# A change to a kernel

A Trainium2 kernel in Tile for eight cores. Each change is traced through the code before it is run; then its result is given, and at the end why.

## The inputs

From the reference program:

~~~python
D_MODEL = 1024
BATCH = 1
SEQ = 512
DEPTH = 1
PLE_DIM = 256
MOBA_HEADS = 8
MOBA_HEAD_DIM = D_MODEL // 16
MOBA_WIDTH = MOBA_HEADS * MOBA_HEAD_DIM
MOBA_BLOCK = 256
MOBA_TOPK = 3
MOBA_Q_CHUNK = 64
RET_HEADS = 4
RET_HEAD_DIM = D_MODEL // 8
RET_WIDTH = RET_HEADS * RET_HEAD_DIM
RET_CHUNK = 256
MIX_WIDTH = MOBA_WIDTH + RET_WIDTH
IN_PROJ_WIDTH = 3 * MOBA_WIDTH + 4 * RET_WIDTH
SEQ_PAD_MULTIPLE = 256
D_FF = 2816
CONV_WIDTH = 3
RMS_EPS = 1e-6
GN_EPS = 1e-5
kernel_name = "hymba_moba_retnet_convffn_ple"
_drawn_inputs = setup_float32
def setup_float32(seed: int = 0) -> dict:
    key = jax.random.key(0)
    ks = jax.random.split(key, 17)
    f32 = jnp.float32
    def nrm(k, shape, scale):
        return jax.random.normal(k, shape, f32) * scale
    def gain(k, shape):
        return 1.0 + 0.02 * jax.random.normal(k, shape, f32)
    return {
        "x": nrm(ks[0], (BATCH, SEQ, D_MODEL), 1.0),
        "p": nrm(ks[1], (DEPTH, BATCH, SEQ, PLE_DIM), 1.0),
        "attn_norm": gain(ks[2], (DEPTH, D_MODEL)),
        "w_in": nrm(ks[3], (DEPTH, D_MODEL, IN_PROJ_WIDTH), D_MODEL ** -0.5),
        "ret_norm": gain(ks[4], (DEPTH, RET_WIDTH)),
        "w_out": nrm(ks[5], (DEPTH, MIX_WIDTH, D_MODEL), MIX_WIDTH ** -0.5),
        "ffn_norm": gain(ks[6], (DEPTH, D_MODEL)),
        "w_up": nrm(ks[7], (DEPTH, D_MODEL, D_FF), D_MODEL ** -0.5),
        "w_gate": nrm(ks[8], (DEPTH, D_MODEL, D_FF), D_MODEL ** -0.5),
        "conv_w": nrm(ks[9], (DEPTH, CONV_WIDTH, D_FF), CONV_WIDTH ** -0.5),
        "conv_b": nrm(ks[10], (DEPTH, D_FF), 0.01),
        "w_down": nrm(ks[11], (DEPTH, D_FF, D_MODEL), D_FF ** -0.5),
        "ple_norm": gain(ks[12], (DEPTH, D_MODEL)),
        "w_ple": nrm(ks[13], (DEPTH, PLE_DIM, D_MODEL), PLE_DIM ** -0.5),
        "w_ple_gate": nrm(ks[14], (DEPTH, D_MODEL, D_MODEL), D_MODEL ** -0.5),
        "final_norm": gain(ks[15], (D_MODEL,)),
    }
def setup_float32(seed=0):
    import zlib
    import numpy as np
    out = dict(_drawn_inputs(seed))
    spreads = {}
    factors = {'attn_norm': 3.098,
     'ret_norm': 7.192,
     'ffn_norm': 10.718,
     'conv_b': 31.787,
     'ple_norm': 200.0,
     'final_norm': 23.374,
     'p': 6.569,
     'w_ple': 6.536,
     'w_ple_gate': 8.0}
    for name, (base, spread) in spreads.items():
        noise = np.random.default_rng([zlib.crc32(name.encode()), seed]).standard_normal(out[name].shape)
        drawn = base * np.exp(spread * noise) if base else spread * noise
        out[name] = __import__('jax').numpy.asarray(drawn.astype(out[name].dtype))
    for name, factor in factors.items():
        out[name] = (out[name] * factor).astype(out[name].dtype)
    return out
def setup_inputs():
    return {k: jnp.asarray(v).astype(jnp.bfloat16) for k, v in setup_float32(0).items()}
~~~

## The kernel

This version passes the check below.

~~~python
import math
import numpy as np
from concourse import mybir, bass
ALL = ("core_a", "core_b", "hbm")
F32, F16, BF = mybir.dt.float32, mybir.dt.float16, mybir.dt.bfloat16
I32 = mybir.dt.int32
ACT = mybir.ActivationFunctionType
ALU = mybir.AluOpType
AX = mybir.AxisListType
ENG = mybir.EngineType
S, D, NC = 512, 1024, 8
NH = 2
T = S // NH
RC = T // NC
NR = NH * RC
FF = 2816 // NC
MT = ((0, 128), (128, 128), (256, 96))
GROUP = [list(range(8))]
def input_shard_spec():
    return {
        "w_out": (None, None, ALL),
        "w_up": (None, None, ALL),
        "w_gate": (None, None, ALL),
        "w_down": (None, ALL, None),
        "conv_w": (None, None, ALL),
        "conv_b": (None, ALL),
    }
def kernel(tc, ins, outs):
    nc = tc.nc
    V, A, G, PE, SP = nc.vector, nc.scalar, nc.gpsimd, nc.tensor, nc.sync
    out = outs[0]
    x = ins["x"][0]
    w_in = ins["w_in"][0]
    head = np.zeros((8, 128, 2), np.float32)
    for c in range(8):
        head[c, :, 0] = 2.0 ** -(c + 1)
        head[c, :, 1] = math.log1p(-(2.0 ** (-5 - c // 2)))
    head_d = nc.inline_tensor(head, name="head_consts")
    stack = []
    def enter(cm):
        stack.append(cm)
        return cm.__enter__()
    sb = enter(tc.tile_pool(name="sb", bufs=1))
    wk = enter(tc.tile_pool(name="wk", bufs=2))
    pq = enter(tc.tile_pool(name="pq", bufs=8, space=bass.MemoryType.PSUM))
    def psum(shape, dt=F32):
        return pq.tile(shape, dt, name="p")
    pid = SP.partition_id()
    enter(tc.manual_schedule(engines={ENG.PE, ENG.Activation, ENG.DVE, ENG.SP}))
    xx2 = [sb.tile([128, 2, D], BF, name=f"x{i}", tag=f"big{i}") for i in range(2)]
    xt = [xx2[i // 2][:, i % 2, :] for i in range(4)]
    A.preload_act_table_set("natural_log_exp_and_others")
    va = sb.tile([8, 128], BF, name="va")
    A.dma_start(out=va[:], in_=ins["attn_norm"][0].rearrange("(k p) -> k p", p=128))
    for i in range(4):
        (SP, A)[i // 2].dma_start(out=xt[i], in_=x[128 * i:128 * i + 128, :])
    vec = sb.tile([16, 128], BF, name="vec")
    headc = sb.tile([128, 2], F32, name="headc")
    SP.dma_start(out=headc[:], in_=head_d[bass.ds(pid, 1), :, :].rearrange("a p c -> (a p) c"))
    def wcols(dst, off, n):
        return SP.dma_start(out=dst, in_=w_in[:, bass.ds(off, n)].rearrange("(k p) c -> p k c", p=128))
    pair = (pid // 2) * 128
    own = pid * 64
    oth = (pid // 2) * 256 + 64 - pid * 64
    wmqk = sb.tile([128, 8, 128], BF, name="wmqk")
    wrqk = sb.tile([128, 8, 256], BF, name="wrqk")
    wv = sb.tile([128, 8, 256], BF, name="wv")
    wcols(wmqk[:, :, 0:64], own, 64)
    wcols(wmqk[:, :, 64:128], own + 512, 64)
    wcols(wrqk[:, :, 0:128], pair + 1536, 128)
    wcols(wrqk[:, :, 128:256], pair + 2048, 128)
    wcols(wv[:, :, 0:64], own + 1024, 64)
    wcols(wv[:, :, 64:128], own + 2560, 64)
    wcols(wv[:, :, 128:192], oth + 2560, 64)
    wcols(wv[:, :, 192:256], own + 3072, 64)
    gret = sb.tile([128, 1], BF, name="gret")
    SP.dma_start(out=gret[64:128, :], in_=ins["ret_norm"][0, bass.ds(own, 64)].rearrange("(p o) -> p o", o=1))
    fno = sb.tile([128, 1], BF, name="fno")
    SP.dma_start(out=fno[:], in_=ins["ffn_norm"][0, bass.ds(pid * 128, 128)].rearrange("(p o) -> p o", o=1))
    wo = sb.tile([128, 8, 128], BF, name="wo")
    for p0 in (0, 64):
        SP.dma_start(out=wo[p0:p0 + 64], in_=ins["w_out"][0, 8 * p0:8 * p0 + 512, :].rearrange("(r p) n -> p r n", p=64))
    xr = sb.tile([128, 4, 128], BF, name="xr")
    SP.dma_start(out=xr[:], in_=x[:, bass.ds(pid * 128, 128)].rearrange("(i p) c -> p i c", p=128))
    cvr = sb.tile([4, FF], BF, name="cvr")
    SP.dma_start(out=cvr[0:3, :], in_=ins["conv_w"][0])
    SP.dma_start(out=cvr[3:4, :], in_=ins["conv_b"][:, :])
    for j, src in enumerate((ins["ple_norm"][0], ins["final_norm"])):
        SP.dma_start(out=vec[8 * j:8 * j + 8, :], in_=src.rearrange("(k p) -> k p", p=128))
    wu = sb.tile([128, 8, FF], BF, name="wu")
    wg = sb.tile([128, 8, FF], BF, name="wg")
    for q in range(2):
        SP.dma_start(out=wu[:, 4 * q:4 * q + 4, :],
                     in_=ins["w_up"][0, 512 * q:512 * q + 512, :].rearrange("(k p) c -> p k c", p=128))
    def sp_after(anchor, **kw):
        d = SP.dma_start(**kw)
        tc.add_manual_dep(d.ins, anchor.ins.name,
                          mybir.DependencyInfo(mybir.DependencyClass.Sync, mybir.DependencyReason.DATA),
                          reason="load order")
    for q in range(2):
        SP.dma_start(out=wg[:, 4 * q:4 * q + 4, :],
                     in_=ins["w_gate"][0, 512 * q:512 * q + 512, :].rearrange("(k p) c -> p k c", p=128))
    wd = sb.tile([128, 3, D], BF, name="wd")
    po = sb.tile([NR, 256], BF, name="po")
    wp = sb.tile([128, 2, D], BF, name="wp")
    wpg = sb.tile([128, 8, D], BF, name="wpg")
    def load_wd(anchor):
        sp_after(anchor, out=wd[:, 0:2, :], in_=ins["w_down"][0, 0:256, :].rearrange("(k p) n -> p k n", p=128))
        sp_after(anchor, out=wd[0:96, 2, :], in_=ins["w_down"][0, 256:352, :])
    def load_wp(anchor):
        for h in range(NH):
            sp_after(anchor, out=po[RC * h:RC * h + RC, :], in_=ins["p"][0, 0, bass.ds(pid * RC + T * h, RC), :])
        sp_after(anchor, out=wp[:], in_=ins["w_ple"][0].rearrange("(k p) n -> p k n", p=128))
    def load_wpg(anchor, qs):
        for q in qs:
            sp_after(anchor, out=wpg[:, 2 * q:2 * q + 2, :],
                     in_=ins["w_ple_gate"][0, 256 * q:256 * q + 256, :].rearrange("(k p) n -> p k n", p=128))
    wrm = sb.tile([128, 512], BF, name="wrm")
    V.memset(wrm[:], 0.0)
    ones16 = sb.tile([128, 128], F16, name="ones16")
    V.memset(ones16[:], 1.0)
    id16 = sb.tile([128, 128], F16, name="id16")
    G.affine_select(id16[:], ones16[:], [[-1, 128]], ALU.is_equal, 0.0, base=0, channel_multiplier=1)
    idb = sb.tile([128, 128], BF, name="idb")
    V.tensor_copy(idb[:], id16[:])
    onesb = sb.tile([128, 128], BF, name="onesb")
    V.memset(onesb[:], 1.0)
    cst = sb.tile([128, 5], F32, name="cst")
    V.memset(cst[:, 0:1], 1e-6)
    V.memset(cst[:, 1:2], 1e-5)
    V.memset(cst[:, 2:3], -0.5 * math.log(128.0))
    V.memset(cst[:, 3:5], -0.5)
    eps6, eps5, lns = cst[:, 0:1], cst[:, 1:2], cst[:, 2:3]
    diff = sb.tile([128, 512], F32, name="diff", tag="big2")
    G.iota(diff[:], [[1, 512]], base=0, channel_multiplier=-1, allow_small_or_imprecise_dtypes=True)
    epsr = sb.tile([128, RC], BF, name="epsr")
    V.memset(epsr[:], 2.0 ** -17)
    onese = sb.tile([128, 128], F16, name="onese")
    V.memset(onese[:], 1e-6 * 2.0 ** 17 * D / 128)
    meanc = sb.tile([128, 2], F16, name="meanc")
    V.memset(meanc[:, 0:1], 1.0 / D)
    V.memset(meanc[:, 1:2], 1e-6 * 2.0 ** 17 / 128)
    def warm(n, cols=512):
        ps = psum([128, 512])
        for _ in range(n):
            PE.matmul(ps[:, 0:cols], wrm[:, 0:128], wrm[:, 0:cols], start=True, stop=True)
    gT = sb.tile([128, 32], F32, name="gT")
    dgf = sb.tile([128, 8, 128], F16, name="dgf")
    def load_gains():
        gps = psum([128, 8], BF)
        PE.transpose(gps[:], va[:], idb[0:8, 0:8])
        V.tensor_copy(gT[:, 0:8], gps[:])
    def load_gains2():
        gps = psum([128, 16], BF)
        PE.transpose(gps[:], vec[:], idb[0:16, 0:16])
        V.tensor_copy(gT[:, 16:32], gps[:])
    def final_gains(ms):
        for m in ms:
            V.tensor_scalar(dgf[:, m, :], id16[:], gT[:, 24 + m:25 + m], None, ALU.mult)
    def gbc(j, n=RC):
        return gT[:, 8 * j:8 * j + 8].unsqueeze(2).to_broadcast([128, 8, n])
    decay = sb.tile([128, 512], F32, name="decay")
    alibi = sb.tile([128, 512], F16, name="alibi")
    def tables_act():
        dect = sb.tile([128, 512], F32, name="dect", tag="big3")
        A.activation(dect[:], diff[:], ACT.Exp, scale=headc[:, 1:2], bias=lns)
        G.affine_select(decay[:], dect[:], [[1, 512]], ALU.is_ge, 0.0, base=0, channel_multiplier=-1)
    def tables_dve():
        alt = sb.tile([128, 512], F16, name="alt")
        V.tensor_scalar(alt[:], diff[:], -384.0, headc[:, 0:1], ALU.add, ALU.mult)
        G.affine_select(alibi[:], alt[:], [[-1, 512]], ALU.is_ge, -60000.0, base=384, channel_multiplier=1)
    cw = sb.tile([128, 3, 4], F32, name="cw")
    dgc = sb.tile([128, 3, 3, 128], F16, name="dgc")
    def conv_t():
        cps = psum([128, 3, 4], BF)
        for m, (c0, cn) in enumerate(MT):
            PE.transpose(cps[0:cn, m, :], cvr[:, c0:c0 + cn], idb[0:4, 0:4])
        return cps
    def conv_ev(cps):
        V.tensor_copy(cw[:, 0:2, :], cps[:, 0:2, :])
        V.tensor_copy(cw[0:96, 2, :], cps[0:96, 2, :])
    def conv_dg(m):
        cn = MT[m][1]
        for j in range(3):
            A.activation(dgc[0:cn, m, j, 0:cn], id16[0:cn, 0:cn], ACT.Copy, scale=cw[0:cn, m, j:j + 1])
    hT = sb.tile([128, 8, S], F16, name="hT")
    rs1 = sb.tile([128, 4], F32, name="rs1")
    ss1 = sb.tile([128, 4], F32, name="ss1")
    def norm_sq(i, eng):
        junk = wk.tile([128, D], BF, name="junk")
        if eng is A:
            A.activation(junk[:], xt[i], ACT.Square, scale=1.0 / 32, accum_out=ss1[:, i:i + 1])
        else:
            V.scalar_tensor_tensor(junk[:], xt[i], 1.0 / D, xt[i], ALU.mult, ALU.mult,
                                   accum_out=ss1[:, i:i + 1])
    def norm_rs(i):
        A.activation(rs1[:, i:i + 1], ss1[:, i:i + 1], ACT.Ln, bias=eps6)
        A.activation(rs1[:, i:i + 1], rs1[:, i:i + 1], ACT.Exp, scale=-0.5)
    nps = {}
    ndg = {}
    def norm_dg(i):
        dg = sb.tile([128, 128], F16, name=f"dg{i}")
        A.activation(dg[:], id16[:], ACT.Copy, scale=rs1[:, i:i + 1])
        ndg[i] = dg
    def norm_mm(i):
        dg = ndg[i]
        for kk in range(2):
            ps = psum([128, 4, 128])
            for k in range(4):
                kc = 4 * kk + k
                PE.matmul(ps[:, k, :], xt[i][:, 128 * kc:128 * kc + 128], dg[:], start=True, stop=True)
            nps[i, kk] = ps
    def norm_ev(i, kk, eng):
        ps = nps[i, kk]
        if eng is V:
            V.tensor_tensor(hT[:, 4 * kk:4 * kk + 4, 128 * i:128 * i + 128], ps[:],
                            gT[:, 4 * kk:4 * kk + 4].unsqueeze(2).to_broadcast([128, 4, 128]), ALU.mult)
        else:
            for k in range(4 * kk, 4 * kk + 4):
                A.activation(hT[:, k, 128 * i:128 * i + 128], ps[:, k - 4 * kk, :], ACT.Copy, scale=gT[:, k:k + 1])
    xrT = sb.tile([128, S], F32, name="xrT")
    peT = sb.tile([128, 8, NR], F32, name="peT")
    fnf = sb.tile([128, 1], F32, name="fnf")
    def own_cols():
        ps = psum([128, 4, 128], BF)
        for i in range(4):
            PE.transpose(ps[:, i, :], xr[:, i, :], idb[:])
        return ps
    def own_cols_ev(ps):
        V.tensor_copy(xrT[:], ps[:].rearrange("p i c -> p (i c)"))
        V.tensor_copy(fnf[:], fno[:])
    def ple_t():
        ps = psum([128, 2, NR], BF)
        for k in range(2):
            PE.transpose(ps[:, k, :], po[:, 128 * k:128 * k + 128], idb[0:NR, 0:NR])
        pT = sb.tile([128, 2, NR], BF, name="pT")
        V.tensor_copy(pT[:], ps[:])
        return pT
    def ple_part(pT):
        ps2 = psum([128, 8, NR])
        for m in range(8):
            for k in range(2):
                PE.matmul(ps2[:, m, :], wp[:, k, 128 * m:128 * m + 128], pT[:, k, :], start=(k == 0), stop=(k == 1))
        return ps2
    def ple_ev(ps2):
        A.activation(peT[:], ps2[:], ACT.Copy, scale=0.5)
    qT = sb.tile([64, S], F16, name="qT")
    kT = sb.tile([64, S], F16, name="kT")
    rqT = sb.tile([128, S], F16, name="rqT")
    rkT = sb.tile([128, S], F16, name="rkT")
    vvh = [sb.tile([128, 2, 192], F16, name=f"vv{h}") for h in range(NH)]
    vv = [vvh[i // 2][:, i % 2, :] for i in range(4)]
    def hs(h):
        return slice(T * h, T * h + T)
    pqk, pr_, = {}, {}
    def qk_mm(h, ks=range(8)):
        if ks[0] == 0:
            pqk[h] = psum([128, T])
        for k in ks:
            PE.matmul(pqk[h][:], wmqk[:, k, :], hT[:, k, hs(h)], start=(k == 0), stop=(k == 7))
    def qk_ev(h):
        A.activation(qT[:, hs(h)], pqk[h][0:64, :], ACT.Copy, scale=0.125)
        V.tensor_copy(kT[:, hs(h)], pqk[h][64:128, :])
    def r_mm(h, j, ks=range(8)):
        if ks[0] == 0:
            pr_[h, j] = psum([128, T])
        ps = pr_[h, j]
        for k in ks:
            PE.matmul(ps[:], wrqk[:, k, 128 * j:128 * j + 128], hT[:, k, hs(h)], start=(k == 0), stop=(k == 7))
    def r_ev(h, j, eng):
        dst = (rqT, rkT)[j]
        if eng is A:
            A.activation(dst[:, hs(h)], pr_[h, j][:], ACT.Copy)
        else:
            V.tensor_copy(dst[:, hs(h)], pr_[h, j][:])
    pvs, sgs = {}, {}
    def v_mm(h, iis=(0, 1)):
        if iis[0] == 0:
            pvs[h] = psum([128, 2, 256])
        ps = pvs[h]
        for ii in iis:
            i = 2 * h + ii
            for k in range(8):
                PE.matmul(ps[:, ii, :], hT[:, k, 128 * i:128 * i + 128], wv[:, k, :], start=(k == 0), stop=(k == 7))
    def v_ev(h):
        A.activation(vvh[h][:], pvs[h][:, :, 0:192], ACT.Copy)
    def g_act(h):
        e = sb.tile([128, 2, 64], F32, name=f"sge{h}")
        sgs[h] = e
        A.activation(e[:], pvs[h][:, :, 192:256], ACT.Exp, scale=-1.0)
        A.activation(e[:], e[:], ACT.Ln, bias=1.0)
        A.activation(e[:], e[:], ACT.Exp, scale=-1.0)
    def g_ev(h):
        V.tensor_tensor(sgs[h][:], sgs[h][:], pvs[h][:, :, 192:256], ALU.mult)
    mixT = [sb.tile([128, 8, RC], F16, name=f"mixT{h}") for h in range(NH)]
    def mixcols(h, p0, ii, n=128):
        return mixT[h][p0:p0 + 64].rearrange("p s r -> p (s r)")[:, 128 * ii:128 * ii + n]
    prs, dgl, ptp = {}, {}, {}
    scs, lls = {}, {}
    def sc_mm(i):
        n = 128 * (i + 1)
        sc = psum([128, 512])
        PE.matmul(sc[:, 0:n], id16[:], alibi[:, 384 - 128 * i:512], start=True, stop=False)
        PE.matmul(sc[:, 0:n], qT[:, 128 * i:128 * i + 128], kT[:, 0:n], start=False, stop=True)
        scs[i] = sc
    def sc_exp(i):
        n = 128 * (i + 1)
        sc = scs[i]
        nm = sb.tile([128, 1], F32, name=f"nm{i}")
        V.tensor_reduce(nm[:], sc[:, 0:n], AX.X, ALU.max, negate=True)
        pr = sb.tile([128, n], F16, name=f"pr{i}")
        l = sb.tile([128, 1], F32, name=f"l{i}")
        A.activation(pr[:], sc[:, 0:n], ACT.Exp, bias=nm[:], accum_out=l[:])
        prs[i], lls[i] = pr, l
    def sc_dg(i):
        rl = sb.tile([128, 1], F32, name=f"rl{i}")
        V.reciprocal(rl[:], lls[i][:])
        dg = sb.tile([128, 128], F16, name=f"dgl{i}")
        A.activation(dg[:], id16[:], ACT.Copy, scale=rl[:])
        dgl[i] = dg
    def moba_t(i, eng):
        n = 128 * (i + 1)
        pt = psum([128, 512])
        for j in range(i + 1):
            mm = PE.matmul(pt[:, 128 * j:128 * j + 128], prs[i][:, 128 * j:128 * j + 128], dgl[i][:], start=True, stop=True)
        pts = sb.tile([128, n], F16, name=f"pts{i}")
        if eng is A:
            A.activation(pts[:], pt[:, 0:n], ACT.Copy)
        else:
            V.tensor_copy(pts[:], pt[:, 0:n])
        ptp[i] = pts
        return mm
    mos = {}
    def mo_mm(h):
        o = psum([64, T])
        for ii in range(2):
            i = 2 * h + ii
            for j in range(i + 1):
                mm = PE.matmul(o[:, 128 * ii:128 * ii + 128], vv[j][:, 0:64], ptp[i][:, 128 * j:128 * j + 128],
                          start=(j == 0), stop=(j == i))
        mos[h] = o
        return mm
    def mo_ev(h):
        A.activation(mixcols(h, 0, 0, T), mos[h][:], ACT.Copy)
    stt = {}
    def ret_s(h):
        for j in range(2 * (h + 1)):
            q0 = max(T * h, 128 * j)
            w = T * h + T - q0
            ps = psum([128, T])
            PE.matmul(ps[:, 0:w], rkT[:, 128 * j:128 * j + 128], rqT[:, q0:q0 + w], start=True, stop=True)
            st = sb.tile([128, w], F16, name=f"st{h}{j}")
            stt[h, j] = (st, q0)
            V.tensor_tensor(st[:], ps[:, 0:w], decay[:, q0 - 128 * j:q0 - 128 * j + w], ALU.mult)
    ons = {}
    ops = {}
    def ret_o(h):
        o = psum([128, 2, 128])
        for ii in range(2):
            i = 2 * h + ii
            for j in range(i + 1):
                st, q0 = stt[h, j]
                c = 128 * i - q0
                PE.matmul(o[:, ii, :], st[:, c:c + 128], vv[j][:, 64:192], start=(j == 0), stop=(j == i))
        ops[h] = o
    gns = {}
    def ret_bn(h):
        o = ops[h]
        ba = wk.tile([128, 2, 2], F32, name="ba")
        bs = wk.tile([128, 2, 6], F32, name="bs")
        for ii in range(2):
            V.bn_stats(bs[:, ii, :], o[:, ii, :])
        for ii in range(2):
            V.bn_aggr(ba[:, ii, :], bs[:, ii, :])
        gns[h] = ba
    def ret_gn(h):
        o, ba = ops[h], gns[h]
        rs = wk.tile([128, 2], F32, name="grs")
        A.activation(rs[:], ba[:, :, 1], ACT.Ln, bias=eps5)
        A.activation(rs[:], rs[:], ACT.Exp, scale=-0.5)
        on = sb.tile([128, 2, 64], F32, name=f"on{h}")
        for ii in range(2):
            V.tensor_scalar(on[:, ii, :], o[:, ii, 0:64], ba[:, ii, 0:1], rs[:, ii:ii + 1], ALU.subtract, ALU.mult)
        og = sb.tile([128, 2, 64], F16, name=f"og{h}")
        V.tensor_tensor(og[:], on[:], sgs[h][:], ALU.mult)
        ons[h] = og
    def ret_t(h):
        tp = psum([128, T], F16)
        for ii in range(2):
            PE.transpose(tp[64:128, 128 * ii:128 * ii + 128], ons[h][:, ii, :], id16[:])
        return V.tensor_scalar(mixcols(h, 64, 0, T), tp[64:128, :], gretf[64:128, :], None, ALU.mult)
    def rsqrt_dve(ps, h):
        y = sb.tile([128, RC], F32, name=f"ny{h}")
        a = sb.tile([128, RC], F32, name=f"na{h}")
        yield y
        V.tensor_scalar(y[:].bitcast(I32), ps.bitcast(I32), -0.5, float(0x5F3759DF + (5 << 23)), ALU.mult, ALU.add)
        yield
        for _ in range(2):
            V.tensor_tensor(a[:], y[:], y[:], ALU.mult)
            yield
            V.scalar_tensor_tensor(a[:], a[:], -0.5 / D, ps, ALU.mult, ALU.mult)
            yield
            V.scalar_tensor_tensor(y[:], a[:], 1.5, y[:], ALU.add, ALU.mult)
            yield
    def bc(t):
        return t[:].unsqueeze(1).to_broadcast([128, 8, RC])
    def gather(dst, src, stream, **kw):
        with tc.collective(replica_groups=GROUP, shared_outs=[dst], sems=1, stream=stream) as cc:
            inc = cc.remote_dma_broadcast_einops(dst, src, remote_sem=cc.sems[0], **kw)
            cc.wait_inc(cc.sems[0], inc, acquire=[dst])
    hA, mixR = {}, {}
    x2o, rdg, part, rsb = {}, {}, {}, {}
    ssA = {}
    def attn_send(h):
        mixR[h] = sb.tile([128, 8, T], F16, name=f"mixR{h}")
        gather(mixR[h][:], mixT[h][:].rearrange("p s r -> p (s r)"), f"m{h}", repeat="R P F -> S P R F")
    pao, sqs = {}, {}
    def ao_mm(h):
        ps = psum([128, T])
        for r in range(8):
            mm = PE.matmul(ps[:], wo[:, r, :], mixR[h][:, r, :], start=(r == 0), stop=(r == 7))
        pao[h] = ps
        return mm
    def attn_out(h):
        x2 = sb.tile([128, T], F32, name=f"x2o{h}")
        x2o[h] = x2
        V.tensor_tensor(x2[:], pao[h][:], xrT[:, hs(h)], ALU.add)
        sq = wk.tile([128, T], BF, name="sqo")
        A.activation(sq[:], x2[:], ACT.Square)
        h2 = sb.tile([128, T], F16, name=f"h2{h}")
        V.tensor_scalar(h2[:], x2[:], fnf[:], None, ALU.mult)
        hA[h] = sb.tile([128, 8, T], F16, name=f"hA{h}")
        gather(hA[h][:], h2[:], f"g{h}", repeat="R P F -> S P R F")
        sqs[h] = sq
    def ao_ss(h):
        sq, x2 = sqs[h], x2o[h]
        ss = psum([128, 2])
        for t in range(2):
            PE.matmul(ss[:, t:t + 1], sq[:, 128 * t:128 * t + 128], onesb[:, 0:1], start=True, stop=True)
        so = sb.tile([128, 2], F32, name=f"so{h}")
        V.tensor_copy(so[:], ss[:])
        ssA[h] = sb.tile([128, 8, 2], F32, name=f"ssA{h}")
        gather(ssA[h][:], so[:], f"s{h}", repeat="R P F -> S P R F")
    def resid(h):
        x2 = x2o[h]
        p = sb.tile([128, 8 * 9 * RC], BF, name=f"part{h}", tag=f"big{h}")
        part[h] = (p[:, 0:8 * 5 * RC].rearrange("p (s m r) -> p s m r", s=8, m=5),
                   p[:, 8 * 5 * RC:].rearrange("p (s m r) -> p s m r", s=8, m=4))
        A.activation(part[h][0][:, :, 4, :].bitcast(F16), x2[:].rearrange("p (s r) -> p s r", s=8), ACT.Copy)
    def rows_dg(h):
        s2 = sb.tile([128, 2], F32, name=f"s2{h}")
        V.tensor_reduce(s2[:], ssA[h][:].rearrange("p r t -> p t r"), AX.X, ALU.add)
        G.tensor_scalar(s2[:], s2[:], 1.0 / D, 1e-6, ALU.mult, ALU.add)
        r2 = sb.tile([128, 2], F32, name=f"r2{h}")
        G.tensor_tensor(r2[:], s2[:], cst[:, 3:5], ALU.pow)
        rdg["r2", h] = r2
    def rows_dg2(h):
        r2 = rdg["r2", h]
        dg = sb.tile([128, 2, 128], F16, name=f"dgr{h}")
        for t in range(2):
            V.tensor_scalar(dg[:, t, :], id16[:], r2[:, t:t + 1], None, ALU.mult)
        rdg[h] = dg
    def rows_bc(h):
        ps = psum([128, T])
        PE.matmul(ps[:], ones16[:], rdg[h][:].rearrange("p t c -> p (t c)"), start=True, stop=True)
        rsb[h] = sb.tile([128, T], F32, name=f"rsb{h}")
        A.activation(rsb[h][:], ps[:], ACT.Copy)
    act, fps = {}, {}
    up = [sb.tile([128, S + 2], F16, name=f"u{m}") for m in range(3)]
    for m in range(3):
        G.memset(up[m][:, 0:2], 0.0)
    def ffn_mm(h, m, parts=(0, 1)):
        c0, cn = MT[m]
        if parts[0] == 0:
            fps[h, m] = psum([128, 2, T])
        ps, first = fps[h, m], None
        for j in parts:
            w = (wu, wg)[j]
            for k in range(8):
                mm = PE.matmul(ps[0:cn, j, :], w[:, k, c0:c0 + cn], hA[h][:, k, :], start=(k == 0), stop=(k == 7))
                first = first or mm
        return first
    fg, fc = {}, {}
    def act_u(h, m):
        cn, t = MT[m][1], T * h
        V.tensor_tensor(up[m][0:cn, t + 2:t + T + 2], fps[h, m][0:cn, 0, :], rsb[h][0:cn], ALU.mult)
    def act_g(h, m):
        cn = MT[m][1]
        gs = sb.tile([128, T], F16, name=f"gs{h}{m}", tag=f"gs{m}")
        V.tensor_tensor(gs[0:cn], fps[h, m][0:cn, 1, :], rsb[h][0:cn], ALU.mult)
        fg[h, m] = gs
    def conv_ve(h, m):
        cn, u, t = MT[m][1], up[m], T * h
        c = sb.tile([128, T], F32, name=f"cv{h}{m}", tag=f"cv{m}")
        A.activation(c[0:cn], u[0:cn, t + 2:t + T + 2], ACT.Identity, scale=cw[0:cn, m, 2:3], bias=cw[0:cn, m, 3:4])
        fc[h, m] = c
    def conv_ve2(h, m):
        cn, u, t, c = MT[m][1], up[m], T * h, fc[h, m]
        V.scalar_tensor_tensor(c[0:cn], u[0:cn, t + 1:t + T + 1], cw[0:cn, m, 1:2], c[0:cn], ALU.mult, ALU.add)
        V.scalar_tensor_tensor(c[0:cn], u[0:cn, t:t + T], cw[0:cn, m, 0:1], c[0:cn], ALU.mult, ALU.add)
        ge = sb.tile([128, T], F16, name=f"ge{h}{m}", tag=f"ge{m}")
        A.activation(ge[0:cn], c[0:cn], ACT.Gelu_apprx_tanh)
        fc[h, m] = ge
    def conv_pe(h, m):
        cn, t = MT[m][1], T * h
        cp = psum([128, T])
        for j in range(3):
            PE.matmul(cp[0:cn, :], dgc[0:cn, m, j, 0:cn], up[m][0:cn, t + j:t + j + T], start=(j == 0), stop=(j == 2))
        ge = sb.tile([128, T], F16, name=f"ge{h}{m}", tag=f"ge{m}")
        A.activation(ge[0:cn], cp[0:cn, :], ACT.Gelu_apprx_tanh, bias=cw[0:cn, m, 3:4])
        fc[h, m] = ge
    def act_c(h, m):
        c0, cn = MT[m]
        a = sb.tile([128, T], BF, name=f"act{h}{m}")
        act[h, m] = a
        V.tensor_tensor(a[0:cn], fc[h, m][0:cn], fg[h, m][0:cn], ALU.mult)
    def down(h, mp):
        ps = psum([128, 2, T])
        for j in range(2):
            m = 2 * mp + j
            for k, (c0, cn) in enumerate(MT):
                PE.matmul(ps[:, j, :], wd[0:cn, k, 128 * m:128 * m + 128], act[h, k][0:cn], start=(k == 0), stop=(k == 2))
        for j in range(2):
            m = 2 * mp + j
            dst = part[h][m // 4][:, :, m % 4, :]
            src = ps[:, j, :].rearrange("p (s r) -> p s r", s=8)
            if m == 7 or (h == 0 and m in (1, 4)):
                V.tensor_copy(dst, src)
            else:
                A.activation(dst, src, ACT.Copy)
    pdn = {}
    def down_a(mps):
        for mp in mps:
            pdn[mp] = psum([128, 2, T])
            for j in range(2):
                m = 2 * mp + j
                for k, (c0, cn) in enumerate(MT[:2]):
                    PE.matmul(pdn[mp][:, j, :], wd[0:cn, k, 128 * m:128 * m + 128], act[1, k][0:cn],
                              start=(j == 0 and k == 0), stop=False)
    def down_b(ms):
        for m in ms:
            mp, j = m // 2, m % 2
            PE.matmul(pdn[mp][:, j, :], wd[0:96, 2, 128 * m:128 * m + 128], act[1, 2][0:96], start=False, stop=(j == 1))
            if j == 0:
                continue
            dst = part[1][mp // 2][:, :, 2 * (mp % 2):2 * (mp % 2) + 2, :]
            src = pdn[mp][:].rearrange("p j (s r) -> p s j r", s=8)
            if mp % 2:
                A.activation(dst, src, ACT.Copy)
            else:
                V.tensor_copy(dst, src)
    ts = {}
    def tail_send(h, a):
        n = (5, 4)[a] * RC
        rcv = sb.tile([128, 8, n], BF, name=f"rcv{h}{a}")
        ts["rcv", h, a] = rcv
        gather(rcv[:], part[h][a].rearrange("p s m r -> p s (m r)"), f"r{h}{a}", rearrange="R P S F -> S P R F")
    def tail_acc(h):
        ac = [psum([128, 4, RC]) for _ in range(2)]
        for a in range(2):
            PE.matmul(ac[a][:], id16[:], ts["rcv", h, 0][:, 4 * a:4 * a + 4, 4 * RC:].bitcast(F16),
                      start=True, stop=False)
            for r in range(8):
                PE.matmul(ac[a][:], idb[:], ts["rcv", h, a][:, r, 0:4 * RC], start=False, stop=(r == 7))
        ts["x3", h] = ac
    def tail_x3(h):
        x3h = sb.tile([128, 8, RC], F16, name=f"x3h{h}")
        sq = wk.tile([128, 8, RC], BF, name="sq")
        gb = gbc(2)
        for a in range(2):
            m = slice(4 * a, 4 * a + 4)
            if a:
                A.activation(sq[:, m, :], ts["x3", h][a][:], ACT.Square)
            V.scalar_tensor_tensor(x3h[:, m, :], ts["x3", h][a][:], 1.0 / 16, gb[:, m, :], ALU.mult, ALU.mult)
            if not a:
                A.activation(sq[:, m, :], ts["x3", h][a][:], ACT.Square)
        ts["x3h", h], ts["sq3", h] = x3h, sq
    def tail_ss(h):
        ps = psum([128, RC])
        for m in range(8):
            PE.matmul(ps[:], onesb[:], ts["sq3", h][:, m, :], start=(m == 0), stop=False)
        PE.matmul(ps[:], onese[:], epsr[:], start=False, stop=True)
        ts["ssz", h] = ps
    def tail_zmm(h, ms):
        x3h = ts["x3h", h]
        for m in ms:
            if m % 4 == 0:
                ts["z", h, m // 4] = psum([128, 4, RC])
            z = ts["z", h, m // 4]
            for k in range(8):
                PE.matmul(z[:, m % 4, :], wpg[:, k, 128 * m:128 * m + 128], x3h[:, k, :],
                          start=(k == 0), stop=(k == 7))
    def tail_rs(h, n=7):
        if ("it", h) not in ts:
            ts["it", h] = rsqrt_dve(ts["ssz", h][:], h)
            ts["rsz", h] = next(ts["it", h])
        for _ in range(n):
            next(ts["it", h])
    for h in range(NH):
        ts["x4", h] = sb.tile([128, 8, RC], F32, name=f"x4{h}")
        ts["xh", h] = sb.tile([128, 8, RC], F16, name=f"xh{h}")
        ts["sq", h] = sb.tile([128, 8, RC], BF, name=f"sqy{h}")
    def tail_t(h, a):
        v = ts["x4", h][:, 4 * a:4 * a + 4, :]
        V.tensor_tensor(v, ts["z", h, a][:], ts["rsz", h][:].unsqueeze(1).to_broadcast([128, 4, RC]), ALU.mult)
        A.activation(v, v, ACT.Tanh, scale=8.0)
    def tail_g(h, a):
        v = ts["x4", h][:, 4 * a:4 * a + 4, :]
        V.scalar_tensor_tensor(v, v, 1.0, peT[:, 4 * a:4 * a + 4, RC * h:RC * h + RC], ALU.add, ALU.mult)
    def tail_add(h, a):
        m = slice(4 * a, 4 * a + 4)
        V.tensor_tensor(ts["xh", h][:, m, :], ts["x4", h][:, m, :], ts["x3", h][a][:], ALU.add)
        A.activation(ts["sq", h][:, m, :], ts["xh", h][:, m, :], ACT.Square)
    def tail_y(h):
        xh, sq = ts["xh", h], ts["sq", h]
        tp = [psum([RC, 4, 128]) for _ in range(2)]
        ss = psum([RC, 1])
        def tr(m):
            PE.matmul(tp[m // 4][:, m % 4, :], xh[:, m, :], dgf[:, m, :], start=True, stop=True)
        for m in range(4):
            tr(m)
        for m in range(8):
            PE.matmul(ss[:], sq[:, m, :], meanc[:, 0:1], start=(m == 0), stop=False)
        PE.matmul(ss[:], epsr[:], meanc[:, 1:2], start=False, stop=True)
        for m in range(4, 8):
            tr(m)
        ts["ssy", h], ts["tp", h] = ss, tp
    def tail_yrs(h):
        ss = ts["ssy", h]
        r = wk.tile([RC, 1], F32, name="nrr")
        t = wk.tile([RC, 1], F32, name="nr")
        V.tensor_copy(t[:], ss[:])
        G.tensor_tensor(r[:], t[:], cst[0:RC, 3:4], ALU.pow)
        ts["rs", h] = r
    def tail_out(h):
        tp, rs = ts["tp", h], ts["rs", h]
        y = sb.tile([RC, D], BF, name=f"y{h}", tag=f"big{2 + h}")
        y0 = tp[0][:].rearrange("p m c -> p (m c)")
        if h:
            V.tensor_scalar(y[:, 0:512], y0, rs[:], None, ALU.mult)
        else:
            A.activation(y[:, 0:512], y0, ACT.Copy, scale=rs[:])
        A.activation(y[:, 512:1024], tp[1][:].rearrange("p m c -> p (m c)"), ACT.Copy, scale=rs[:])
        yall = sb.tile([RC, 8, D], BF, name=f"yall{h}")
        rows = out[0, T * h:T * h + T, :].rearrange("(s r) n -> r s n", s=8)
        n = RC // (h + 1)
        for p0 in range(0, RC, n):
            gather(yall[p0:p0 + n], y[p0:p0 + n], f"y{h}{p0}", repeat="R P F -> S P R F")
        for p0 in range(0, RC, n):
            SP.dma_start(out=rows[p0:p0 + n], in_=yall[p0:p0 + n])
    warm(8)
    norm_sq(0, A)
    norm_sq(1, V)
    norm_rs(0)
    norm_dg(0)
    load_gains()
    norm_mm(0)
    norm_rs(1)
    norm_dg(1)
    warm(2)
    norm_mm(1)
    norm_ev(0, 0, V)
    norm_ev(0, 1, V)
    norm_ev(1, 0, V)
    norm_ev(1, 1, V)
    warm(1)
    norm_sq(2, A)
    norm_rs(2)
    norm_dg(2)
    norm_sq(3, A)
    tables_dve()
    qk_mm(0)
    qk_ev(0)
    norm_rs(3)
    norm_dg(3)
    r_mm(0, 0)
    tables_act()
    norm_mm(2)
    r_mm(0, 1)
    r_ev(0, 0, A)
    sc_mm(0)
    sc_mm(1)
    r_ev(0, 1, V)
    sc_exp(0)
    sc_exp(1)
    ret_s(0)
    norm_mm(3)
    sc_dg(0)
    sc_dg(1)
    norm_ev(2, 0, V)
    norm_ev(2, 1, V)
    norm_ev(3, 0, V)
    norm_ev(3, 1, A)
    v_mm(0)
    moba_t(0, V)
    moba_t(1, V)
    v_ev(0)
    g_act(0)
    qk_mm(1, range(0, 4))
    ret_o(0)
    mo_mm(0)
    qk_mm(1, range(4, 8))
    ocp = own_cols()
    ccp = conv_t()
    gretf = sb.tile([128, 1], F32, name="gretf")
    ret_bn(0)
    g_ev(0)
    ret_gn(0)
    mo_ev(0)
    qk_ev(1)
    r_mm(1, 0)
    conv_ev(ccp)
    V.tensor_copy(gretf[64:128, :], gret[64:128, :])
    mixed = ret_t(0)
    conv_dg(0)
    attn_send(0)
    load_wd(mixed)
    r_mm(1, 1)
    own_cols_ev(ocp)
    r_ev(1, 0, A)
    conv_dg(1)
    conv_dg(2)
    sc_mm(2)
    sc_mm(3)
    r_ev(1, 1, V)
    sc_exp(2)
    sc_exp(3)
    sc_dg(2)
    sc_dg(3)
    ao_mm(0)
    attn_out(0)
    ret_s(1)
    v_mm(1)
    ao_ss(0)
    v_ev(1)
    g_act(1)
    an = moba_t(2, V)
    load_wp(an)
    load_gains2()
    moba_t(3, A)
    ret_o(1)
    ret_bn(1)
    g_ev(1)
    rows_dg(0)
    ffn_mm(0, 0, (0,))
    mo_mm(1)
    ret_gn(1)
    mo_ev(1)
    A.preload_act_table_set("gelu_apprx_tanh_and_others")
    ret_t(1)
    attn_send(1)
    rows_dg2(0)
    ffn_mm(0, 0, (1,))
    resid(0)
    rows_bc(0)
    load_wpg(ffn_mm(0, 1), (0, 1))
    act_u(0, 0)
    act_g(0, 0)
    pT = ple_t()
    final_gains(range(0, 5))
    ao_mm(1)
    conv_pe(0, 0)
    act_u(0, 1)
    act_g(0, 1)
    final_gains(range(5, 8))
    attn_out(1)
    ffn_mm(0, 2, (0,))
    conv_pe(0, 1)
    ao_ss(1)
    ffn_mm(0, 2, (1,))
    act_c(0, 0)
    act_u(0, 2)
    act_g(0, 2)
    act_c(0, 1)
    pps = ple_part(pT)
    conv_pe(0, 2)
    rows_dg(1)
    act_c(0, 2)
    rows_dg2(1)
    ple_ev(pps)
    load_wpg(ffn_mm(1, 0), (2, 3))
    resid(1)
    rows_bc(1)
    down(0, 0)
    act_u(1, 0)
    conv_ve(1, 0)
    act_g(1, 0)
    down(0, 1)
    conv_ve2(1, 0)
    down(0, 2)
    act_c(1, 0)
    down(0, 3)
    act_c(1, 0)
    tail_send(0, 0)
    tail_send(0, 1)
    ffn_mm(1, 1)
    act_u(1, 1)
    act_g(1, 1)
    ffn_mm(1, 2, (0,))
    conv_pe(1, 1)
    ffn_mm(1, 2, (1,))
    act_c(1, 1)
    act_u(1, 2)
    act_g(1, 2)
    down_a((0, 1))
    conv_pe(1, 2)
    down_a((2, 3))
    act_c(1, 2)
    down_b(range(4))
    tail_send(1, 0)
    down_b(range(4, 8))
    tail_send(1, 1)
    tail_acc(0)
    tail_x3(0)
    tail_ss(0)
    tail_zmm(0, range(0, 4))
    tail_rs(0)
    tail_t(0, 0)
    tail_acc(1)
    tail_zmm(0, (4, 5))
    tail_x3(1)
    tail_ss(1)
    tail_zmm(0, (6, 7))
    tail_zmm(1, range(0, 8))
    tail_rs(1, 3)
    tail_t(0, 1)
    tail_rs(1, 1)
    tail_g(0, 0)
    tail_rs(1, 1)
    tail_g(0, 1)
    tail_rs(1, 1)
    tail_add(0, 0)
    tail_rs(1, 1)
    tail_add(0, 1)
    tail_t(1, 0)
    tail_t(1, 1)
    tail_y(0)
    tail_yrs(0)
    tail_g(1, 0)
    tail_g(1, 1)
    tail_add(1, 0)
    tail_add(1, 1)
    tail_out(0)
    tail_y(1)
    tail_yrs(1)
    tail_out(1)
    for cm in reversed(stack):
        cm.__exit__(None, None, None)
~~~

## The check

Each version is built for the chip and then run in the instruction-level simulator with its race detector on. The run must end, and the outputs must be finite and agree with the reference within bounds. A version can fail by a data race, a semaphore race, a deadlock, NaN or inf, wrong values, a read of memory that it has not written, or a refusal by the build. The simulator fills memory that was never written with NaN and refuses most reads of bytes that still belong to an earlier tile. Tile gives a tile its slot at its first write; tiles of one tag take their slots in the order in which the code first writes them, while other ready work may be reordered; a deadlock over slots is found when the kernel is built. The race detector takes semaphore waits and drains, with what follows from them, as order. Queue order serves between TensorE's matmuls and transposes, except in the row-tile case below; on another engine it does not order a compute instruction's write after an earlier compute instruction's read, whatever the distance. It also counts as data races, when nothing orders them, two engines on one PSUM bank and 32-partition quadrant, reads included; two matmuls from different row tiles of one tiling mode into one bank and quadrant; and two Pool instructions in which different Q7 cores both read or both write the same 16 partitions, the cores being counted from each operand's start partition. A wait on an engine's compute instruction covers its earlier compute instructions. Most reads of SBUF or PSUM bytes last written under another tensor's name are refused, padding included.

## Change 1, to the kernel above

~~~diff
--- before.py
+++ after.py
@@ -1,6 +1,7 @@
 import math
 import numpy as np
 from concourse import mybir, bass
+from concourse.libnrt import PhysicalAddress, get_dma_mask_from_physical, logical_to_physical_core_id
 ALL = ("core_a", "core_b", "hbm")
 F32, F16, BF = mybir.dt.float32, mybir.dt.float16, mybir.dt.bfloat16
 I32 = mybir.dt.int32
@@ -140,6 +141,9 @@
     meanc = sb.tile([128, 2], F16, name="meanc")
     V.memset(meanc[:, 0:1], 1.0 / D)
     V.memset(meanc[:, 1:2], 1e-6 * 2.0 ** 17 / 128)
+    yall = [sb.tile([RC, 8, D], BF, name=f"yall{h}") for h in range(NH)]
+    V.memset(yall[0][:].bitcast(F32), 0.0)
+    G.memset(yall[1][:].bitcast(F32), 0.0)
     def warm(n, cols=512):
         ps = psum([128, 512])
         for _ in range(n):
@@ -529,14 +533,15 @@
             else:
                 A.activation(dst, src, ACT.Copy)
     pdn = {}
-    def down_a(mps):
-        for mp in mps:
-            pdn[mp] = psum([128, 2, T])
+    def down_a(k):
+        cn = MT[k][1]
+        for mp in range(4):
+            if k == 0:
+                pdn[mp] = psum([128, 2, T])
             for j in range(2):
                 m = 2 * mp + j
-                for k, (c0, cn) in enumerate(MT[:2]):
-                    PE.matmul(pdn[mp][:, j, :], wd[0:cn, k, 128 * m:128 * m + 128], act[1, k][0:cn],
-                              start=(j == 0 and k == 0), stop=False)
+                PE.matmul(pdn[mp][:, j, :], wd[0:cn, k, 128 * m:128 * m + 128], act[1, k][0:cn],
+                          start=(j == 0 and k == 0), stop=False)
     def down_b(ms):
         for m in ms:
             mp, j = m // 2, m % 2
@@ -636,18 +641,27 @@
         tp, rs = ts["tp", h], ts["rs", h]
         y = sb.tile([RC, D], BF, name=f"y{h}", tag=f"big{2 + h}")
         y0 = tp[0][:].rearrange("p m c -> p (m c)")
-        if h:
-            V.tensor_scalar(y[:, 0:512], y0, rs[:], None, ALU.mult)
-        else:
-            A.activation(y[:, 0:512], y0, ACT.Copy, scale=rs[:])
+        V.tensor_scalar(y[:, 0:512], y0, rs[:], None, ALU.mult)
         A.activation(y[:, 512:1024], tp[1][:].rearrange("p m c -> p (m c)"), ACT.Copy, scale=rs[:])
-        yall = sb.tile([RC, 8, D], BF, name=f"yall{h}")
+        to_rank0(h, y)
+    def to_rank0(h, y):
         rows = out[0, T * h:T * h + T, :].rearrange("(s r) n -> r s n", s=8)
-        n = RC // (h + 1)
-        for p0 in range(0, RC, n):
-            gather(yall[p0:p0 + n], y[p0:p0 + n], f"y{h}{p0}", repeat="R P F -> S P R F")
-        for p0 in range(0, RC, n):
-            SP.dma_start(out=rows[p0:p0 + n], in_=yall[p0:p0 + n])
+        dst = yall[h]
+        with tc.collective(replica_groups=GROUP, shared_outs=[dst[:]], sems=1, stream=f"y{h}") as cc:
+            for arm in tc.SwitchCoreId([ENG.Pool]):
+                rank = arm.logical % 8
+                base = arm.logical - rank
+                phys = [logical_to_physical_core_id(base + r, arm.node_id_4) for r in range(8)]
+                if rank:
+                    pa = PhysicalAddress.from_phys(phys[0], node_id=arm.node_id_4)
+                    cc.remote_dma(dst[:, rank, :], y[:], remote_sem=cc.sems[0], pid=pa.pnc, routing_id=pa.rid,
+                                  dma_engine_mask=get_dma_mask_from_physical(phys[rank], phys[0]))
+                else:
+                    inc = sum(get_dma_mask_from_physical(phys[r], phys[0]).bit_count() for r in range(1, 8))
+                    cc.wait_entry_barrier(synchronizes=[dst[:]])
+                    cc.wait_inc(cc.sems[0], inc, acquire=[dst[:]])
+        SP.dma_start(out=rows[:, 0, :], in_=y[:])
+        SP.dma_start(out=rows[:, 1:8, :], in_=dst[:, 1:8, :])
     warm(8)
     norm_sq(0, A)
     norm_sq(1, V)
@@ -714,7 +728,7 @@
     mixed = ret_t(0)
     conv_dg(0)
     attn_send(0)
-    load_wd(mixed)
+    load_wp(mixed)
     r_mm(1, 1)
     own_cols_ev(ocp)
     r_ev(1, 0, A)
@@ -735,50 +749,49 @@
     v_ev(1)
     g_act(1)
     an = moba_t(2, V)
-    load_wp(an)
+    load_wd(an)
+    pT = ple_t()
     load_gains2()
     moba_t(3, A)
     ret_o(1)
     ret_bn(1)
     g_ev(1)
     rows_dg(0)
+    pps = ple_part(pT)
     ffn_mm(0, 0, (0,))
     mo_mm(1)
     ret_gn(1)
     mo_ev(1)
     A.preload_act_table_set("gelu_apprx_tanh_and_others")
+    ffn_mm(0, 0, (1,))
     ret_t(1)
     attn_send(1)
     rows_dg2(0)
-    ffn_mm(0, 0, (1,))
+    ple_ev(pps)
     resid(0)
     rows_bc(0)
-    load_wpg(ffn_mm(0, 1), (0, 1))
+    load_wpg(ffn_mm(0, 1), (0,))
     act_u(0, 0)
+    conv_ve(0, 0)
     act_g(0, 0)
-    pT = ple_t()
-    final_gains(range(0, 5))
     ao_mm(1)
-    conv_pe(0, 0)
     act_u(0, 1)
+    conv_ve(0, 1)
+    conv_ve2(0, 0)
+    attn_out(1)
+    ffn_mm(0, 2)
     act_g(0, 1)
-    final_gains(range(5, 8))
-    attn_out(1)
-    ffn_mm(0, 2, (0,))
-    conv_pe(0, 1)
+    act_c(0, 0)
     ao_ss(1)
-    ffn_mm(0, 2, (1,))
-    act_c(0, 0)
     act_u(0, 2)
+    conv_ve2(0, 1)
+    conv_pe(0, 2)
     act_g(0, 2)
     act_c(0, 1)
-    pps = ple_part(pT)
-    conv_pe(0, 2)
     rows_dg(1)
     act_c(0, 2)
     rows_dg2(1)
-    ple_ev(pps)
-    load_wpg(ffn_mm(1, 0), (2, 3))
+    load_wpg(ffn_mm(1, 0), (1, 2, 3))
     resid(1)
     rows_bc(1)
     down(0, 0)
@@ -791,20 +804,21 @@
     act_c(1, 0)
     down(0, 3)
     act_c(1, 0)
+    final_gains(range(0, 8))
     tail_send(0, 0)
     tail_send(0, 1)
     ffn_mm(1, 1)
     act_u(1, 1)
+    conv_ve(1, 1)
+    ffn_mm(1, 2)
+    act_u(1, 2)
+    conv_ve2(1, 1)
+    down_a(0)
+    conv_pe(1, 2)
     act_g(1, 1)
-    ffn_mm(1, 2, (0,))
-    conv_pe(1, 1)
-    ffn_mm(1, 2, (1,))
     act_c(1, 1)
-    act_u(1, 2)
     act_g(1, 2)
-    down_a((0, 1))
-    conv_pe(1, 2)
-    down_a((2, 3))
+    down_a(1)
     act_c(1, 2)
     down_b(range(4))
     tail_send(1, 0)
~~~

### Trace

1. The hunks, in order.
- Import: three routing helpers.
- Constants: `yall` becomes two early tiles [32, 8, 1024] bf16, zeroed on VectorE (`yall[0]`) and Pool (`yall[1]`).
- `down_a(k)`: loop order over the four `pdn` PSUM banks changes.
- `tail_out`: y's left half always goes to VectorE; the broadcast is replaced by `to_rank0`, with one remote semaphore per half and two output DMAs.
- First order hunk: `load_wp(mixed)` replaces `load_wd(mixed)`.
- Second: `load_wd(an)`; `ple_t`, `ple_part` and `ple_ev` move earlier; `conv_ve`/`conv_ve2` replace `conv_pe` for (0,0) and (0,1), using tags `cv0`, `cv1`, `ge0`, `ge1`; the `wpg` loads are split 1+3.
- Third: `final_gains` moves later; the second-half FFN is reordered with `down_a(0)` and `down_a(1)`.

2. Space. `yall` existed under the same two names, 8·1024·2 = 16384 bytes each, so it adds nothing. New is tag `cv1`, 256·4 = 1024 bytes. `cv0` existed through `conv_ve(1, 0)`. A rough sum of the tiles gives about 192 KiB against about 208 KiB, so growth of 1 KiB is harmless.

3. The memsets. `yall[h][:].bitcast(F32)` is [32, 8, 512] fp32, which covers all 16384 bytes under the tile's own name. Both are SBUF writes, legal on VectorE and Pool. Every core therefore has written bytes behind `in_=dst[:, 1:8, :]`, so no NaN is read on cores 1–7, where nothing arrives.

4. `down_a`: does the new loop break accumulation? Bank mp is [128, 2, 256] fp32 = 2048 bytes. For k=0, mp=0: j=0 has `start=True` and clears the written bits of the bank; j=1 has start False and finds its columns clear, so it overwrites. mp=1..3 do the same in their own banks. For k=1, all eight matmuls add. `down_b` adds k=2 and stops at j=1. The Trainium skill's PSUM page describes exactly this idiom: one first flag per bank, with groups on disjoint columns. No second start hits a bank, so the sums are right.

5. Does `down_a(0)` have its operands? `act[1, 0]` comes from the `act_c(1, 0)` calls before `tail_send(0, 0)`. `down_a(1)` needs `act[1, 1]`, from `act_c(1, 1)`, listed before it. `down_b` needs `act[1, 2]`, from `act_c(1, 2)`, also before. `wd` is loaded under `load_wd(an)` before the first `down(0, 0)`. Closed by that order.

6. PSUM slots, eight in all. At `ple_part`: `ops[1]` and `pps`, with `pvs[1]` freed by `g_ev(1)`. Then `fps[0,0]` and `mos[1]` make four. `ret_t(1)`, `rows_bc(0)` and `fps[0,1]` follow after `ple_ev` has freed `pps`. Next are `pao[1]`, `fps[0,2]`, `ss` and the `conv_pe(0, 2)` tile; `act_g(0, 0)` is listed before `ao_mm(1)` and frees `fps[0,0]`. At the fullest new place, `fps[1,1]`, `fps[1,2]`, four `pdn` and the `conv_pe(1, 2)` tile make seven. Each release stands in program text before any allocation needing it, so the manual order has no slot cycle. The tail's own allocations are untouched.

7. The new convolution path, (0,0) first. `act_u(0, 0)` writes `up[0]` columns 2..257. `conv_ve` reads 2..257, and `conv_ve2` reads 1..256 and 0..255. Columns 0..1 come from `G.memset(up[m][:, 0:2], 0.0)`. `fc[0,0]` is first `c`, then replaced by `ge`; `act_c(0, 0)` comes after `conv_ve2(0, 0)` and `act_g(0, 0)`. For (0,1): `conv_ve`, `conv_ve2`, `act_g`, then `act_c`. For (1,1): `act_u`, `conv_ve`, `conv_ve2`, `act_g`, `act_c`; its columns 256 and 257 were written by `act_u(0, 1)`. All three taps and the bias are present, so values equal the matmul form.

8. Tag reuse. `cv0` serves (0,0), last read by its Gelu, then (1,0). `cv1` serves (0,1), then (1,1). `ge1` of (0,1) is read by `act_c(0, 1)`, well before `conv_ve2(1, 1)`. `gs1` is likewise read before `act_g(1, 1)`. The cross-engine order VectorE → ScalarE → VectorE is the listed order each time, so no engine waits on something behind itself.

9. Moved loads. `ple_t` reads `po`, and `ple_part` reads `wp`; both loads are now anchored on `mixed`, an instruction long before. `load_wd(an)` follows on SP, and its anchor `moba_t(2, V)` precedes `ple_t`, so TensorE waiting on `po` cannot hold it up. `final_gains` reads `gT[:, 24:32]`, written by `load_gains2()`, and `dgf` is read only in `tail_y`. The `wpg` quarters 0 and 1..3 still cover all eight k before `tail_zmm`.

10. `tail_out`: VectorE reads `tp[0]` and ScalarE `tp[1]`, two different banks. `rs` is a [32, 1] fp32 scalar operand in SBUF. Both are legal, and the two halves of `y` are disjoint.

11. `to_rank0`, data. The senders are ranks 1..7. Rank 1 sends `y` [32, 1024] into `dst[:, 1, :]` on rank 0, rank 4 into slot 4, rank 7 into slot 7. Slot 0 comes from rank 0's own `y`. `tail_send` gave slice s to core s, so `(s r)` rows match. Rank 0's output is complete. Cores 1–7 would write their own rows at s=0 and zeros elsewhere. Whether the check reads only rank 0's output is not printed; the zero fill and the name fit a rank-0 output, and eight copies of one output would otherwise fail as F.

12. `to_rank0`, counts. The Trainium skill's DMA page says each participating engine posts +1, all sixteen for an ordinary SWDGE copy; for a masked remote copy it does not say. The sender passes `get_dma_mask_from_physical(phys[rank], phys[0])`, and rank 0 sums `bit_count()` of the same function over r = 1..7. The two sides use identical arguments, so if a masked engine posts one, the wait equals the total and only all seven arrivals meet it. One semaphore per half on its own stream keeps halves from mixing.

13. Can a remote write beat rank 0's memset or the final read? The read follows `cc.wait_inc(cc.sems[0], inc, acquire=[dst[:]])`. The memset is a tracked write to `dst`, named in `shared_outs`, and rank 0 has `cc.wait_entry_barrier(synchronizes=[dst[:]])`; peers wait for a collective's ready signals. How the senders' arm performs that wait is unseen.

14. Hang across cores? Rank 0's Pool may sit in the h=0 switch before `tail_yrs(1)`. Senders' h=0 data needs their own `tail_y(0)` and `tail_yrs(0)` and earlier collectives, not rank 0's `tail_yrs(1)`. No cycle appears.

15. Weighing. Every local reorder closes with a printed producer before its reader, PSUM peaks at seven in the new part, and the accumulation order is sound. The riskiest new access is the remote write into `dst[:, rank, :]`, whose arrivals are covered on the receiving side by `wait_inc` with matching masks. What remains is unseen: which cores' outputs are compared (F), and the sender's barrier (B). The forecast is a pass.

Verdict before the run: it passes the check (chance of passing: 75 in 100).

### Result

The version passed the check.

## Why change 1 passed

A near version read memory that it had not written, or went out of bounds:

~~~text
concourse.bass_interp.WorkerFailure: Worker process crashed during simulation: 2 (exit code 1), 3 (exit code 1), 4 (exit code 1), 5 (exit code 1), 6 (exit code 1), 7 (exit code 1), 8 (exit code 1)
Worker 2 raised RuntimeError: Attempt to read data for sbuf tensor yall0_1277 (id: 180) accessed memory that's uninitialized
(The other workers' errors are in this exception's `raised`, and on stderr.)
~~~

From that version to this one:

~~~diff
--- before.py
+++ after.py
@@ -142,4 +142,7 @@
     V.memset(meanc[:, 0:1], 1.0 / D)
     V.memset(meanc[:, 1:2], 1e-6 * 2.0 ** 17 / 128)
+    yall = [sb.tile([RC, 8, D], BF, name=f"yall{h}") for h in range(NH)]
+    V.memset(yall[0][:].bitcast(F32), 0.0)
+    G.memset(yall[1][:].bitcast(F32), 0.0)
     def warm(n, cols=512):
         ps = psum([128, 512])
@@ -644,5 +647,5 @@
     def to_rank0(h, y):
         rows = out[0, T * h:T * h + T, :].rearrange("(s r) n -> r s n", s=8)
-        dst = sb.tile([RC, 8, D], BF, name=f"yall{h}")
+        dst = yall[h]
         with tc.collective(replica_groups=GROUP, shared_outs=[dst[:]], sems=1, stream=f"y{h}") as cc:
             for arm in tc.SwitchCoreId([ENG.Pool]):
~~~

The risky place is the output read `SP.dma_start(out=rows[:, 1:8, :], in_=dst[:, 1:8, :])`, which all eight cores execute after the join. Only the rank 0 arm announces arrivals; in the other arms a core sends `y` away and nothing lands in its own `dst`. A wait cannot supply those bytes on ranks 1 to 7, so only a local write can.

That write is `V.memset(yall[0][:].bitcast(F32), 0.0)` and `G.memset(yall[1][:].bitcast(F32), 0.0)`. Each [32, 8, 512] fp32 view spans the tile's 16384 bytes per partition, and `dst = yall[h]` keeps the tile's name the same for writer and reader.

The near version made `dst` with `sb.tile(...)` inside `to_rank0` and had no memset. Workers 2 to 8 crashed in its run; the one error printed, worker 2's, names `yall0_1277`, "accessed memory that's uninitialized". Worker 1 is not listed; likely it is rank 0, whose seven slots are filled by its peers.

On rank 0 the read waits because `cc.wait_inc(cc.sems[0], inc, acquire=[dst[:]])` makes this core's later reads of `dst` wait for the count. The deciding rule, no read of unwritten memory, comes from the check's text and the message.

On a chip. No chip run of this version is shown, and a pass in the simulator leaves that open.

The trace in hindsight. Step 3 decided it: the two memsets give cores 1 to 7 written bytes under the name that is read, which is what the near run lacked. Two details of other steps are false, both harmless. Step 6 puts `ret_t(1)` after `ple_ev(pps)`, but it is listed before it, so `pps` still holds its slot there; with `fps[0,0]` and the transpose tile that makes three of eight. Step 7 puts `conv_ve2(0, 1)` before `act_g(0, 1)`, but the code calls `act_g(0, 1)` first; both still come before `act_c(0, 1)`.

Step 12 rested on a guess, that a masked engine posts one increment; the pass shows the count was met, with no race reported. Step 13 left the senders' wait unseen, and the pass reports no race there. Step 14's picture of rank 0's Pool held in the switch is a guess: `cc.wait_inc` by default executes nothing and holds no engine, though the entry barrier could hold it.

The doubt in step 11 is settled for this check: zeros in the other cores' outputs did not fail it.

To carry over. When an all-core gather becomes a send to one rank but every core still runs the read of the receive buffer, check that each non-receiving core writes those bytes itself, under the same tile, before that read.
